# A change to a kernel

A Trainium2 kernel in raw Bass. Each change is traced through the code before it is run; then its result is given, and at the end why.

## The inputs

From the reference program:

~~~python
D_MODEL = 1024
BATCH = 1
SEQ = 256
DEPTH = 1
CHUNK = 64
CONV_K = 4
GDN_HEADS = D_MODEL // 128
GDN_DK = 128
GDN_DV = 128
GDN_QK = GDN_HEADS * GDN_DK
GDN_V = GDN_HEADS * GDN_DV
GDN_CONV_CH = 2 * GDN_QK + GDN_V
SSD_P = 64
SSD_HEADS = D_MODEL // SSD_P
SSD_G = 2
SSD_N = 128
SSD_INNER = SSD_HEADS * SSD_P
SSD_BC = SSD_G * SSD_N
SSD_CONV_CH = SSD_INNER + 2 * SSD_BC
MIX_WIDTH = GDN_V + SSD_INNER
IN_WIDTH = GDN_CONV_CH + GDN_V + 2 * GDN_HEADS + SSD_INNER + SSD_CONV_CH + SSD_HEADS
N_EXPERTS = 32
TOP_K = 4
D_FF = D_MODEL
SWIGLU_ALPHA = 1.702
SWIGLU_LIMIT = 7.0
EXPERT_BLOCK = 128
EPS = 1e-6
_first_inputs = first_inputs
_narrow_inputs = first_inputs
NSA_HEADS = 8
NSA_KV_GROUPS = 2
NSA_HEADS_PER_GROUP = NSA_HEADS // NSA_KV_GROUPS
NSA_HEAD_DIM = 64
CMP_BLOCK = 32
CMP_STRIDE = 16
CMP_RATIO = CMP_BLOCK // CMP_STRIDE
CMP_HIDDEN = 256
SLC_BLOCK = 64
SLC_TOPK = 16
WINDOW = 512
Q_BLOCK = 128
GLA_HEADS = 4
GLA_KEY_DIM = 64
GLA_VAL_DIM = 128
GLA_RANK = 16
def setup_inputs(seed=0):
    out = dict(first_inputs(seed))
    for name, value in second_inputs(seed + 1).items():
        if name != "x":
            out[name + "_2"] = value
    return out
def setup_inputs(seed=0):
    import zlib
    import numpy as np
    out = dict(_drawn_inputs(seed))
    spreads = {}
    factors = {'ssd_d': 8.0,
     'g_mix_2': 8.0,
     'cmp_pos_k_2': 38.218,
     'cmp_w1_k_2': 4.803,
     'cmp_b1_k_2': 64.0,
     'cmp_w2_k_2': 4.559,
     'cmp_b2_k_2': 64.0,
     'cmp_pos_v_2': 33.275,
     'cmp_b1_v_2': 33.64,
     'cmp_b2_v_2': 33.611,
     'gla_b_a_2': 8.0,
     'gla_norm_g_2': 8.0,
     'g_ffn_2': 5.455,
     'b_grp_2': 64.0,
     'b_exp_2': 24.296,
     'g_final_2': 8.287}
    for name, (base, spread) in spreads.items():
        noise = np.random.default_rng([zlib.crc32(name.encode()), seed]).standard_normal(out[name].shape)
        drawn = base * np.exp(spread * noise) if base else spread * noise
        out[name] = jnp.asarray(drawn.astype(out[name].dtype))
    for name, factor in factors.items():
        out[name] = (out[name] * factor).astype(out[name].dtype)
    return out
~~~

## The kernel

This version passes the check below. Parts that the changes do not touch are left out, as marked.

~~~python
import concourse.bass as bass
from concourse import mybir
from contextlib import ExitStack
import math
F32 = mybir.dt.float32
I32 = mybir.dt.int32
ALU = mybir.AluOpType
ACT = mybir.ActivationFunctionType
X_AXIS = mybir.AxisListType.X
P = 128
D = 1024
T = 2
KD = D // P
# ... lines 14 to 17 left out
NE = 32
# ... lines 19 to 24 left out
        self.eng, self.sem, self.n = eng, sem, 0
# ... lines 26 to 30 left out
GH, SH, SP_ = 8, 16, 64
C_GZ, C_BA, C_SZ, C_XBC, C_DT = 3072, 4096, 4112, 5136, 6672
def program(nc, a, out):
    V, A, G, M = nc.vector, nc.scalar, nc.gpsimd, nc.tensor
# ... lines 35 to 38 left out
    def sem(name):
        if cleared:
            given.append(cleared.pop(0))
        else:
            made.append(ctx.enter_context(nc.semaphore(name)))
            given.append(made[-1])
        return given[-1]
# ... lines 46 to 61 left out
    ident = sb("ident", [P, P])
    tri_le = sb("tri_le", [P, P])
    tri_lt = sb("tri_lt", [P, P])
    ones = sb("ones", [P, P])
    small = sb("small", [P, 512])
    NL = 7
# ... lines 68 to 76 stand in the diff
    def ar(at, *dims):
        n = math.prod(dims)
        assert at + n <= 25600, (at, dims)
        v = arena[:, at:at + n]
        if len(dims) == 1:
            return v
        names = "abcd"[:len(dims)]
        pat = f"p ({' '.join(names)}) -> p {' '.join(names)}"
        return v.rearrange(pat, **dict(zip(names, dims)))
    def banks(b, n, *dims):
        v = ps[:, b:b + n, :].rearrange("p a b -> p (a b)")
        names = "abcd"[:len(dims)]
        return v.rearrange(f"p ({' '.join(names)}) -> p {' '.join(names)}", **dict(zip(names, dims)))
    x_res = ar(0, T, D)
    mix = ar(2048, T, 2 * D)
    c_v, c_a, c_g = Chain(V, sem("vector_order")), Chain(A, sem("scalar_order")), Chain(G, sem("gpsimd_order"))
    def vv(ins):
        return c_v(ins)
    def aa(ins):
        return c_a(ins)
    def gg(ins):
        return c_g(ins)
    def bcast(ap, n):
        return ap.unsqueeze(len(ap.shape)).to_broadcast(list(ap.shape) + [n])
    def rep(ap, n):
        return ap.unsqueeze(1).to_broadcast([ap.shape[0], n] + list(ap.shape[1:]))
# ... lines 103 to 105 left out
    pick, quarter, fold2 = folds[:, 0:36], folds[:, 36:40], folds[:, 40:76]
    tmp2 = folds[:, 76:76 + 2 * NE].rearrange("p (t e) -> p t e", t=T)
    eps_t, eps128_t = small[:, 510:511], small[:, 511:512]
    def cols(w, c0, n=512):
        return w[:, c0:c0 + n].rearrange("(k p) n -> p k n", p=P)
# ... lines 111 to 113 left out
    class Ring:
# ... lines 115 to 117 left out
        def add(self, src, shape, released, s):
            before = self.newest.get(s)
            arrivals = 32 if isinstance(src, list) else 16
            if before is not None:
                arrivals += self.chunks[before][4]
            self.newest[s] = len(self.chunks)
            self.chunks.append((src, shape, released, s, arrivals, before))
        def last_uses(self):
            return [(s, *self.chunks[n][2]) for s, n in sorted(self.newest.items(), key=lambda item: item[1])]
        def load(self, sp, upto):
            while self.sent < min(upto, len(self.chunks)):
# ... lines 129 to 131 left out
                if isinstance(src, list):
                    for i in range(2):
                        sp.dma_start(slot(s, k, w)[64 * i:64 * i + 64], src[i]).then_inc(self.full[s], 16)
                else:
                    sp.dma_start(slot(s, k, w), src).then_inc(self.full[s], 16)
                self.sent += 1
        def take(self, pe):
            _, (k, w), _, s, arrivals, _ = self.chunks[self.used]
            pe.wait_ge(self.full[s], arrivals)
            self.used += 1
            return slot(s, k, w)
    w_in, ada_w = a["w_in"][0], a["ada_w"][0]
    ra = Ring("pre1")
# ... lines 145 to 154 stand in the diff
        ra.add(cols(w_in, 512 * j), (KD, 512), (s_gunit, 4 * j + 4), j % 3)
    for j in range(2):
        ra.add(cols(w_in, C_GZ + 512 * j), (KD, 512), (s_gunit, 24 + 2 * j + 2), j)
    s_wout = sem("w_out_chunk_multiplied")
    def add_late(j, s):
        ra.add(cols(ada_w, 512 * j), (KD, 512), (s_ada, j + 1), s)
    def add_out(k, n, released, s):
        ra.add(a["w_out"][0][1024 * k:1024 * k + 1024, 512 * n:512 * n + 512]
# ... lines 163 to 173 left out
    hT = ar(12288, KD, T * P)
    xbcT = ar(14336, 12, T * P)
    convw = sb("convw", [P, 36 * 4 + 12 + 8])
    heads = small[:, 0:64]
    wsm = ar(6144, KD, 32)
    rowsA, rowsB = ar(17408, P), ar(17536, P)
    cond = sb("cond", [P, KD, 32])
# ... lines 181 to 187 left out
    s_const = sem("constants_ready")
    s_rows = sem("parameter_rows_loaded")
    s_small = sem("small_parameters_loaded")
    s_x = sem("x_loaded")
    s_rowc = sem("modulation_rows_loaded")
    s_first = sem("first_transposes")
    s_cw = sem("condition_and_parameter_columns_ready")
    s_hk = sem("modulated_features_ready")
    s_cz = sem("condition_columns_cleared")
    s_part = sem("modulation_sums_taken")
    s_comb = sem("modulation_chunk_ready")
# ... lines 199 to 204 stand in the diff
            for g in range(4):
                last = M.matmul(ps[32 * g:32 * g + 32, bank, :], cond[:, 2 * g + r, :], w[:, 2 * g + r, :],
                                start=(r == 0), stop=(r == 1))
        last.then_inc(s_ada, 1)
    sm = small[:, 96:160].rearrange("p (t c) -> p t c", t=T)
    soft = small[:, 160:208].rearrange("p (t c) -> p t c", t=T)
    dec = small[:, 208:256].rearrange("p (t c) -> p t c", t=T)
    beta = small[:, 256:272].rearrange("p (t c) -> p t c", t=T)
    negA = small[:, 272:296]
    tmp24 = small[:, 296:344].rearrange("p (t c) -> p t c", t=T)
    s_conv = sem("ssd_unit_taken")
    s_act = sem("ssd_convolved")
# ... lines 217 to 225 stand in the diff
        else:
            vv(V.tensor_scalar(dst(u), src, w[3], convw[:, bias0 + u:bias0 + u + 1], ALU.mult, ALU.add))
        for s in (1, 2, 3):
            ins = V.scalar_tensor_tensor(dst(u)[:, s:T * P], src[:, 0:T * P - s], w[3 - s], dst(u)[:, s:T * P],
                                         ALU.mult, ALU.add)
            if s < 3:
                vv(ins)
            else:
                ins.then_inc(taken, 1)
    with nc.Block() as block:
        @block.sync
        def _(sp):
# ... lines 238 to 252 left out
            sp.dma_start(wsm[:, :, 16:32], cols(w_in, C_DT, 16)).then_inc(s_small, 16)
            ra.load(sp, 12)
        @block.gpsimd
        def _(pool):
            gg(G.memset(ident[:, :], 0.0))
            G.memset(cond[:, :, :], 0.0).then_inc(s_cz, 1)
            gg(G.affine_select(out=ident[:, :], in_=ident[:, :], compare_op=ALU.not_equal, fill=1.0,
                               base=0, pattern=[[-1, P]], channel_multiplier=1))
            gg(G.memset(eps_t, EPS))
            G.memset(ones[:, :], 1.0).then_inc(s_const, 1)
            gg(G.memset(eps128_t, EPS * P))
            gg(G.memset(tri_le[:, :], 1.0))
            gg(G.memset(tri_lt[:, :], 1.0))
            gg(G.affine_select(out=tri_le[:, :], in_=tri_le[:, :], compare_op=ALU.is_ge, fill=0.0,
                               base=0, pattern=[[1, P]], channel_multiplier=-1))
            gg(G.affine_select(out=tri_lt[:, :], in_=tri_lt[:, :], compare_op=ALU.is_gt, fill=0.0,
# ... lines 269 to 276 stand in the diff
                gg(G.affine_select(out=m, in_=m, compare_op=ALU.is_ge, fill=0.0, base=-b,
# ... lines 278 to 284 stand in the diff
                               pattern=[[-1, P]], channel_multiplier=1))
# ... lines 286 to 354 stand in the diff
                act.wait_ge(s_ada, i + 1)
                if i >= 2:
                    act.wait_ge(s_comb, i - 1)
                A.activation(early_parts[i % 2], ps[:, 4 + i % 2, :], ACT.Copy).then_inc(s_part, 1)
            act.wait_ge(s_first, 1)
            aa(A.activation(acol, ps[:, 7, 0:32], ACT.Copy))
            act.wait_ge(s_cz, 1)
            A.activation(cond[:, :, 0], acol[:, 0:8], ACT.Silu).then_inc(s_cw, 1)
            act.wait_ge(s_const, 1)
            take_sums(0)
            act.wait_ge(s_x, 16)
            for t in range(T):
# ... lines 367 to 390 stand in the diff
            vv(V.reciprocal(rstd, rstd))
            dve.wait_ge(s_x, 16)
            for t in range(T):
                V.tensor_scalar(hn[:, t, :], x_res[:, t, :], rstd[:, t:t + 1], None, ALU.mult).then_inc(s_h, 1)
            bias = acol[:, 8:24].rearrange("p (m k) -> p m k", m=2)
            for half in range(2):
                dve.wait_ge(s_cw, 1)
                dve.wait_ge(s_comb, 2 * half + 2)
# ... lines 399 to 415 stand in the diff
            vv(V.tensor_scalar(soft, soft, 0.0, None, ALU.max))
            dve.wait_ge(s_sp, 1)
            vv(V.tensor_tensor(soft, soft, tmp24, ALU.add))
            vv(V.scalar_tensor_tensor(dec, soft, -1.0, rep(negA, T), ALU.mult, ALU.mult))
# ... lines 420 to 423 left out
    qkvT = ar(6144, 24, T * P)
# ... lines 425 to 450 left out
    s_gconv = sem("gdn_unit_taken")
# ... lines 452 to 459 left out
    GB = 3
    with nc.Block() as block:
# ... lines 462 to 552 left out
        def _(act):
# ... lines 554 to 598 left out
            for q in range(2):
                A.activation(rsT[:, 8 * q:8 * q + 8, :], rsT[:, 8 * q:8 * q + 8, :], ACT.Ln,
                             bias=(eps128_t, eps_t)[q]).then_inc(s_ln, 1)
# ... lines 602 to 609 left out
        def _(dve):
# ... lines 611 to 613 left out
            def pair_exponents(t, q):
# ... lines 615 to 618 left out
                for h in range(8):
                    ins = V.scalar_tensor_tensor(dmat[:, 8 * q + h, :], ps[:, 6 + h // 4, (h % 4) * P:(h % 4 + 1) * P],
# ... lines 621 to 626 left out
            def operands(t):
# ... lines 628 to 632 left out
                for g in range(2):
                    ins = V.tensor_tensor(abc[:, 8 * g:8 * g + 8, :], dmat[:, 8 * g:8 * g + 8, :],
                                          rep(cbT[:, g, :], 8), ALU.mult)
                ins.then_inc(s_m3, 1)
            def outputs(t):
                vv(V.tensor_tensor(sqh, xh, bcast(heads[:, 48:64], SP_), ALU.mult))
                dve.wait_ge(s_y3, t + 1)
                ins = V.tensor_tensor(yb, ysq, banks(6, 2, 1024), ALU.add)
# ... lines 641 to 648 left out
                V.tensor_tensor(yb, yb, mix[:, t, D:2 * D], ALU.mult).then_inc(s_yg, 1)
            def normed(t):
# ... lines 651 to 653 left out
                    dve.wait_ge(s_p3, 16)
                vv(V.tensor_tensor(yb, yb, sng, ALU.mult))
# ... lines 656 to 662 stand in the diff
                if u in (1, 13):
                    take_groups(t)
# ... lines 665 to 676 left out
    over = [s for s in made if s not in [c_v.sem, c_a.sem, c_g.sem, s_ada, s_wout, s_part, s_comb, s_unit, s_gunit] + ra.full]
    W = 12288
    SETS = ([ar(W + 1024 * i, GH, P) for i in range(8)], [slab(3 + i // 4, 1024 * (i % 4), GH, P) for i in range(8)])
    Lm, Xi, Yi, LM, Q1, qkd, kx, Ug = [(SETS[0][i], SETS[1][i]) for i in range(8)]
# ... lines 681 to 713 left out
    s_L = sem("gdn_L_ready")
    s_kxt = sem("gdn_keys_taken")
# ... lines 716 to 722 stand in the diff
    s_yt = sem("gdn_inverse_transpose_taken")
    s_q1 = sem("gdn_level_product")
    s_q1t = sem("gdn_level_product_taken")
    s_dd = sem("gdn_level_correction")
    s_upd = sem("gdn_inverse_updated")
# ... lines 728 to 833 left out
    class ExpertLoads:
# ... lines 835 to 841 left out
        def load(self, sp, item, j):
            src, k, w = self.chunks(item + j // self.count)[j % self.count]
# ... lines 844 to 891 left out
    def gather_half(x_tok, onehot, half, bank, ready):
# ... lines 893 to 897 left out
        last.then_inc(ready, 1)
# ... lines 899 to 902 left out
    STEPS = [(lv, t, g) for lv in range(1, NL) for t in range(T) for g in range(2)]
    NSTEP = len(STEPS)
    BESIDE = {0: [("mt", 0)], 1: [("sum", 4)], 2: [("spread", 4), ("sum", 5)], 3: [("spread", 5)], 4: [("mt", 1)],
              5: [("out", 0, 0)], 7: [("out", 0, 1)], 8: [("sum", 6)], 9: [("spread", 6), ("sum", 7)], 10: [("spread", 7)],
              11: [("out", 1, 0)], 13: [("out", 1, 1)], 14: [("sum", 8)], 15: [("spread", 8), ("sum", 9)], 16: [("spread", 9)],
              17: [("sum", 10)], 18: [("spread", 10), ("sum", 11)], 19: [("spread", 11)]}
    def cell(b, h):
# ... lines 910 to 919 stand in the diff
            sp.dma_start(gng, row_everywhere(a["gdn_norm_g"][0])).then_inc(s_gn, 16)
            ra.load(sp, 20)
# ... lines 922 to 931 left out
            loads1.load_first(sp, [(2, s_ada, 12), (3, s_mixg, 2), (4, s_mixg, 2), (5, s_mixg, 2), (0, s_wout, 7), (1, s_wout, 8), (6, s_h2, 2), (7, s_lp, 2)])
        @block.gpsimd
        def _(pool):
            for s in over:
# ... lines 936 to 943 stand in the diff
                if lv == 1:
# ... lines 945 to 952 stand in the diff
                if i in (11, 15):
                    tz = i // 4 - 2
                    pool.wait_ge(s_gn, 16)
                    zz = mix[:, tz, 0:D].rearrange("p (h m) -> p h m", h=GH)
                    G.tensor_tensor(zz, zz, rep(gng, GH), ALU.mult).then_inc(s_zg, 1)
# ... lines 958 to 962 left out
        def _(pe):
# ... lines 964 to 969 left out
            def decay_columns(t, b):
                for g in range(2):
                    last = M.matmul(ps[:, b + g, :], tri_le[:, :], bcast(dec[:, t, 4 * g:4 * g + 4], P), start=False, stop=True,
                                    skip_group_check=True)
                last.then_inc(s_grow, 1)
            def per_head(b, fn):
                for h in range(GH):
                    lhsT, rhs = fn(h)
                    last = M.matmul(cell(b, h), lhsT, rhs)
                return last
            def transpose_heads(b, c0, t):
                for h in range(GH):
                    last = M.transpose(cell(b, h), qkvT[:, c0 + h, toks(t)], ident[:, :])
                return last
# ... lines 984 to 991 stand in the diff
                last = M.matmul(ps[:, 7, 16 * t + 8:16 * t + 16], ones[:, :], dec[:, t, 0:8])
            last.then_inc(s_gam, 1)
# ... lines 994 to 996 left out
            per_head(2, lambda h: (qkvT[:, 8 + h, toks(0)], qkvT[:, 8 + h, toks(0)])).then_inc(s_gkk, 1)
            pe.wait_ge(s_gx, 1)
            transpose_heads(6, 8, 0).then_inc(s_kT, 1)
            per_head(4, lambda h: (qkvT[:, 8 + h, toks(0)], qkvT[:, h, toks(0)])).then_inc(s_gqk, 1)
# ... lines 1001 to 1003 left out
            pe.wait_ge(s_L, 1)
# ... lines 1005 to 1008 left out
            per_head(4, lambda h: (qkvT[:, 8 + h, toks(1)], qkvT[:, 8 + h, toks(1)])).then_inc(s_gkk, 1)
# ... lines 1010 to 1014 left out
            transpose_inverse(6, 0)
            pe.wait_ge(s_yt, 1)
# ... lines 1017 to 1022 stand in the diff
                    pe.wait_ge(s_yt, t + 1)
                else:
                    pe.wait_ge(s_upd, i - 3)
                if lv < NL - 1:
                    pe.wait_ge(s_lm, 3 + i)
                if i >= 2:
                    pe.wait_ge(s_q1t, i - 1)
                if i < 2:
# ... lines 1031 to 1038 stand in the diff
            def corrections(i):
                lv, t, g = STEPS[i]
                pe.wait_ge(s_q1t, i + 1)
                if i >= 2:
                    pe.wait_ge(s_upd, i - 1)
                else:
                    pe.wait_ge(s_kxt, 2)
# ... lines 1046 to 1059 stand in the diff
                kind, j = piece[0], piece[1]
                if kind == "mt":
                    if j == 0:
# ... lines 1063 to 1173 left out
        def _(act):
# ... lines 1175 to 1177 left out
            A.activation(eg, gam, ACT.Exp).then_inc(s_ge, 1)
            A.activation(gdk, gdk, ACT.Exp).then_inc(s_ge, 1)
            act.wait_ge(s_grow, 1)
# ... lines 1181 to 1209 stand in the diff
            take_product(0)
            for i in range(NSTEP):
                if i + 1 < NSTEP:
                    take_product(i + 1)
                for piece in BESIDE.get(i, ()):
# ... lines 1215 to 1218 left out
                    elif piece[0] == "sum":
                        j = piece[1]
                        act.wait_ge(s_ada, j + 1)
# ... lines 1222 to 1224 left out
            A.activation(Ug[0][:, 0:4, :], four(0), ACT.Copy).then_inc(s_u0t, 1)
# ... lines 1226 to 1239 left out
            for t in range(T):
                act.wait_ge(s_h2T, t + 1)
                for k2 in range(2):
                    A.activation(h2T[:, 4 * k2:4 * k2 + 4, t * P:(t + 1) * P], four((2, 6)[t] + k2), ACT.Copy).then_inc(s_h2Tt, 1)
                act.wait_ge(s_lp, t + 1)
                A.activation(lgp[:, t, :], ps[:, 4 + 2 * t, 0:P], ACT.Copy).then_inc(s_lpt, 1)
            for t in range(T):
                act.wait_ge(s_nm, t + 1)
                A.activation(gate_of[:, t, 0:NE], lg[:, t, :], ACT.Exp, bias=nm[:, t:t + 1]).then_inc(s_el, 1)
        @block.vector
        def _(dve):
            def lower(t, b):
                dve.wait_ge(s_E, t + 1)
                dve.wait_ge(s_gkk, t + 1)
                for h in range(GH):
                    last = V.scalar_tensor_tensor(Lm[t][:, h, :], cell(b, h), beta[:, t, h:h + 1], Q1[t][:, h, :], ALU.mult, ALU.mult)
# ... lines 1256 to 1262 stand in the diff
            def queries(t, b):
                dve.wait_ge(s_gqk, t + 1)
                V.tensor_tensor(qkd[t], banks(b, 2, GH, P), Q1[t], ALU.mult).then_inc(s_qk, 1)
# ... lines 1266 to 1268 left out
            V.tensor_tensor(gdk, sums[:, :, 1, :], gam, ALU.subtract).then_inc(s_gx, 1)
# ... lines 1270 to 1272 left out
            V.tensor_tensor(kx[0], banks(6, 2, GH, P), bcast(gdk[:, 0, :], P), ALU.mult).then_inc(s_kxt, 1)
# ... lines 1274 to 1279 left out
            V.tensor_tensor(kx[1], banks(2, 2, GH, P), bcast(beg, P), ALU.mult).then_inc(s_kxt, 1)
# ... lines 1281 to 1284 left out
            vv(V.tensor_tensor(qdT, qdT, qkvT[:, 0:8, P:2 * P], ALU.mult))
            def take_part(n, t, b, done):
                dve.wait_ge(s_wout, done)
                at = slice(512 * n, 512 * n + 512)
                vv(V.tensor_tensor(wo_t, ps[:, b, :], mods[:, 0, at], ALU.mult))
# ... lines 1290 to 1311 stand in the diff
                        dve.wait_ge(s_comb, j + 1)
                        m, half = divmod(j - 4, 2)
                        part = mods[:, m, 512 * half:512 * half + 512]
# ... lines 1315 to 1326 left out
            V.tensor_copy(Ug[0][:, 4:8, :], four(1)).then_inc(s_u0t, 1)
# ... lines 1328 to 1381 left out
    def experts(loads, x_tok):
# ... lines 1383 to 1402 left out
        with nc.Block() as block:
# ... lines 1404 to 1423 left out
            def _(pe):
                def scatter():
                    for t in range(T):
                        for j in range(2):
                            last = M.matmul(ps[:, 2 * t + j, :], GT[halves[j], t, :], y2[halves[j], :], start=False, stop=False,
                                            skip_group_check=True)
# ... lines 1430 to 1585 left out
    S = (ar(B + 3072, 1024), ar(B + 4096, 1024))
# ... lines 1587 to 1610 left out
    NH, NG, DH, NCB = 8, 2, 64, 15
# ... lines 1612 to 1660 left out
    UNITS = [(0, 1, 0), (0, 2, 0), (0, 0, 0), (1, 0, 0), (1, 1, 0), (1, 1, 1), (1, 2, 0), (1, 2, 1)]
    NU = len(UNITS)
    LAST = {2: 0, 7: 1}
    def shape_of(n):
        t, br, half = UNITS[n]
# ... lines 1666 to 1668 left out
    def heads_of(n):
        t, br, half = UNITS[n]
# ... lines 1671 to 1678 left out
    LH, LK, LV, LR, SUB = 4, 64, 128, 16, 16
# ... lines 1680 to 1773 left out
    with nc.Block() as block:
# ... lines 1775 to 1844 left out
        def _(pe):
# ... lines 1846 to 1855 left out
            def queries_by_keys(n):
                t, br, half = UNITS[n]
                k, Lk = shape_of(n)
                b0 = 2 * (n % 2)
                for g, c, r, at, _ in heads_of(n):
                    rows = slice(DH * r, DH * r + DH)
# ... lines 1862 to 1864 left out
                for r in range(2):
                    if br == 0:
                        dst, mask = ps[:, b0 + r, 0:4 * DH], cm[:, t, :, :].rearrange("p a b -> p (a b)")
                    else:
                        dst, mask = scores(n)[:, r, :, Lk - P:Lk], rep(caus, k)
                    last = M.matmul(dst, ident[:, :], mask, start=False, stop=True, skip_group_check=True)
                last.then_inc(s_sc, 1)
            def transposes(n):
                t, br, half = UNITS[n]
# ... lines 1874 to 1884 left out
            def values(n):
                t, br, half = UNITS[n]
# ... lines 1887 to 2035 left out
            for i in range(NSUB):
# ... lines 2037 to 2040 left out
                for h in range(LH):
# ... lines 2042 to 2044 left out
                    if i < HALF:
                        dst = ps[:, 4 + h % 2, 256 * hp + SUB * i:256 * hp + SUB * i + SUB]
                    else:
                        dst = ps[:, 2 + h % 2, P * hp + SUB * i - P:P * hp + SUB * i - P + SUB]
# ... lines 2049 to 2146 left out
        def _(act):
            taken = [0]
# ... lines 2149 to 2153 left out
            def exponentials(n):
                k, Lk = shape_of(n)
                act.wait_ge(s_mx, n + 1)
                src = scores(n)
                for g, c, r, at, place in heads_of(n):
                    last = A.activation(S[n % 2][:, place * Lk:(place + 1) * Lk], src[:, r, at, :], ACT.Exp,
                                        bias=nmax[:, k * r + at:k * r + at + 1], scale=DH ** -0.5,
# ... lines 2161 to 2273 left out
        def _(dve):
# ... lines 2275 to 2334 left out
            for kv in range(2):
                for g in range(NG):
                    for i in range(2):
                        rows = slice(DH * i, DH * i + DH)
                        tokens = cT2[rows, 2 * kv + g, :].rearrange("p (m j i) -> p m j i", j=8, i=2)
                        for jh in range(2):
                            dst = Fc[rows, kv, 8 * jh:8 * jh + 8, 16 * g:16 * g + NCB].rearrange("p j n -> p n j")
                            pos_ = rep(posT[rows, 16 * kv + 8 * jh:16 * kv + 8 * jh + 8], NCB)
                            ins = V.tensor_tensor(dst, tokens[:, jh:jh + NCB, :, i], pos_, ALU.add)
# ... lines 2344 to 2348 left out
            for n, (t, br, half) in enumerate(UNITS):
# ... lines 2350 to 2357 left out
                elif n == 7:
# ... lines 2359 to 2368 left out
                    for hp in range(2):
                        ins = V.tensor_tensor(bex[:, hp, :].rearrange("p (n s) -> p n s", s=SUB),
# ... lines 2371 to 2414 left out
            for i in range(NSUB):
# ... lines 2416 to 2419 left out
                for hp in range(2):
                    at = 256 - SUB * (i + 1) + keys.start
                    ins = V.scalar_tensor_tensor(kt[:, hp, keys], b_[:, hp, keys], refs[:, hp, i:i + 1],
# ... lines 2423 to 2662 left out
~~~

## The check

Each version is built for the chip and then run in the instruction-level simulator with its race detector on. The run must end, and the outputs must be finite and agree with the reference within bounds. A version can fail by a data race, a semaphore race, a deadlock, NaN or inf, wrong values, a read of memory that it has not written, or a refusal by the build. The simulator fills memory that was never written with NaN and refuses most reads of bytes that still belong to an earlier tile.

## Change 1, to the kernel above

~~~diff
--- before.py
+++ after.py
@@ -68,9 +68,6 @@
     masks = sb("masks", [P, NL + 3, P])
     neg_u = masks[:, NL, :]
     pos_l = masks[:, NL + 1, :]
-    HB = P // 2
-    BLOCKS = (slice(0, HB), slice(HB, P))
-    ident2 = masks[:, NL - 1, 0:HB]
     gng = masks[:, NL + 2, :]
     arena = sb("arena", [P, 25600])
     ps = ctx.enter_context(nc.psum_tensor("ps", [P, 8, 512], F32))
@@ -145,10 +142,17 @@
     s_ada = sem("ada_chunk_multiplied")
     s_unit = sem("ssd_projection_ready")
     s_gunit = sem("gdn_projection_ready")
-    for i, j in enumerate((0, 2, 1, 3)):
-        ra.add(cols(ada_w, 512 * j), (KD, 512), (s_ada, i + 1), i)
-    for j in range(3):
+    def add_early(i):
+        ra.add(cols(ada_w, 512 * (0, 2, 1, 3)[i]), (KD, 512), (s_ada, i + 1), i)
+    def add_xbc(j):
         ra.add(cols(w_in, C_XBC + 512 * j), (KD, 512), (s_unit, 4 * j + 4), (4, 5, 0)[j])
+    add_early(0)
+    add_early(1)
+    add_xbc(0)
+    add_xbc(1)
+    add_early(2)
+    add_early(3)
+    add_xbc(2)
     for j in range(2):
         ra.add(cols(w_in, C_SZ + 512 * j), (KD, 512), (s_unit, 12 + 2 * j + 2), 1 + j)
     for j in range(6):
@@ -199,6 +203,14 @@
     s_ss = sem("squares_summed")
     s_h = sem("normed_ready")
     s_hTt = sem("normed_transposed_taken")
+    s_xh = sem("second_features_taken")
+    s_nr = sem("narrow_products_ready")
+    s_npt = sem("narrow_parts_taken")
+    def unit_bank(u):
+        return ps[:, (2, 3, 0, 1)[u % 4] if u < 8 else 6 + u % 2, T * P * (u // 4 % 2 if u < 8 else u // 2 % 2):][:, 0:T * P]
+    def gate_bank(u):
+        return ps[:, (4, 5, 2, 3)[u - 12], :]
+    narrow_parts = ar(17408, T * P)
     def modulation_sums(pe, cond, bank):
         w = ra.take(pe)
         for r in range(2):
@@ -217,9 +229,8 @@
     s_zt = sem("ssd_gate_taken")
     s_sm = sem("narrow_taken")
     s_sp = sem("softplus_steps")
-    def conv_unit(dve, u, nbanks, dst, tap0, bias0, ready, taken, taps, bank0=0):
+    def conv_unit(dve, u, src, dst, tap0, bias0, ready, taken, taps):
         dve.wait_ge(ready, u + 1)
-        src = ps[:, (u + bank0) % nbanks, 0:T * P]
         w = [convw[:, tap0 + k * taps + u:tap0 + k * taps + u + 1] for k in range(4)]
         if bias0 is None:
             vv(V.tensor_scalar(dst(u), src, w[3], None, ALU.mult))
@@ -269,8 +280,7 @@
                                base=0, pattern=[[1, P]], channel_multiplier=-1))
             gg(G.memset(masks[:, 0:NL + 1, :], 0.0))
             gg(G.memset(pos_l, 0.0))
-            gg(G.tensor_tensor(ident2, ident[:, 0:HB], ident[:, HB:P], ALU.add))
-            for lv in range(NL - 1):
+            for lv in range(NL):
                 b = 1 << lv
                 m = masks[:, lv, :].rearrange("p (n j) -> p n j", j=2 * b)
                 gg(G.memset(m[:, :, 0:b], 1.0))
@@ -278,7 +288,6 @@
                                    pattern=[[-2 * b, P // (2 * b)], [0, 2 * b]], channel_multiplier=1))
                 gg(G.affine_select(out=m, in_=m, compare_op=ALU.is_ge, fill=0.0, base=2 * b - 1,
                                    pattern=[[2 * b, P // (2 * b)], [0, 2 * b]], channel_multiplier=-1))
-                gg(G.tensor_tensor(masks[:, lv, 0:HB], masks[:, lv, 0:HB], masks[:, lv, HB:P], ALU.add))
             gg(G.affine_select(out=neg_u, in_=neg_u, compare_op=ALU.is_ge, fill=-BIG, base=0,
                                pattern=[[1, P]], channel_multiplier=-1))
             gg(G.affine_select(out=pos_l, in_=pos_l, compare_op=ALU.is_gt, fill=BIG, base=0,
@@ -286,69 +295,87 @@
             gg(G.tensor_tensor(pick[:, 0:32], ident[:, 0:32], ident[:, 32:64], ALU.add))
             gg(G.tensor_tensor(pick[:, 0:32], pick[:, 0:32], ident[:, 64:96], ALU.add))
             gg(G.tensor_tensor(pick[:, 0:32], pick[:, 0:32], ident[:, 96:128], ALU.add))
-            gg(G.tensor_copy(pick[:, 32:36], pick[:, 0:4]))
+            G.tensor_copy(pick[:, 32:36], pick[:, 0:4]).then_inc(s_const, 1)
             gg(G.tensor_tensor(fold2, ident[:, 0:36], ident[:, 64:100], ALU.add))
             for g in range(4):
                 gg(G.memset(quarter[:, g:g + 1], 0.0))
                 gg(G.memset(quarter[32 * g:32 * g + 32, g:g + 1], 1.0))
         @block.tensor
         def _(pe):
-            def early_sums(i):
-                modulation_sums(pe, cond, 4 + i % 2)
+            def spread(i):
                 pe.wait_ge(s_part, i + 1)
                 for q in range(4):
                     last = M.matmul(ps[:, 7 - i // 2, 4 * (i % 2) + q:4 * (i % 2) + q + 1],
                                     early_parts[i % 2][:, q * P:(q + 1) * P], ones[:, 0:1])
                 last.then_inc(s_comb, 1)
+            def half_unit(u, w, half):
+                for k in range(4 * half, 4 * half + 4):
+                    if u == 0:
+                        pe.wait_ge(s_hk, k + 1)
+                    last = M.matmul(unit_bank(u), w[:, k, (u % 4) * P:(u % 4 + 1) * P], hT[:, k, :], start=(k == 0 and not 4 <= u < 8),
+                                    stop=(k == KD - 1), skip_group_check=True)
+                if half:
+                    last.then_inc(s_unit, 1)
             pe.wait_ge(s_const, 1)
             pe.wait_ge(s_rowc, 48)
             M.transpose(ps[:, 7, 0:32], rowsC[0:32, :], ident[0:32, 0:32]).then_inc(s_first, 1)
             pe.wait_ge(s_cw, 1)
-            early_sums(0)
+            modulation_sums(pe, cond, 4)
+            spread(0)
             for t in range(T):
                 pe.wait_ge(s_h, t + 1)
                 for k in range(KD):
                     last = M.transpose(ps[:, k // 2, (k % 2) * 256 + t * P:(k % 2) * 256 + (t + 1) * P],
                                        hn[:, t, k * P:(k + 1) * P], ident[:, :])
             last.then_inc(s_first, 1)
-            early_sums(1)
-            early_sums(2)
-            early_sums(3)
-            for j in range(3):
-                w = ra.take(pe)
-                for c in range(4):
-                    u = 4 * j + c
-                    if u >= 8:
-                        pe.wait_ge(s_conv, u - 7)
-                    if u == 3:
-                        pe.wait_ge(s_cw, 3)
-                    for k in range(KD):
-                        if u == 0 and k == 4:
-                            pe.wait_ge(s_rows, 48)
-                            M.transpose(ps[:, 7, 64:160], rowsA[0:96, :], ident[0:96, 0:96])
-                            M.transpose(ps[:, 7, 160:220], rowsB[0:60, :], ident[0:60, 0:60]).then_inc(s_first, 1)
-                        if u == 0:
-                            pe.wait_ge(s_hk, k + 1)
-                        last = M.matmul(ps[:, (u + 4) % 8, 0:T * P], w[:, k, c * P:(c + 1) * P], hT[:, k, :],
-                                        start=(k == 0), stop=(k == KD - 1))
-                    last.then_inc(s_unit, 1)
+            modulation_sums(pe, cond, 5)
+            spread(1)
+            w = [ra.take(pe), None]
+            pe.wait_ge(s_xh, 2)
+            for u in range(8):
+                if u == 2:
+                    pe.wait_ge(s_hk, 4)
+                if u == 4:
+                    pe.wait_ge(s_rows, 48)
+                    M.transpose(ps[:, 7, 64:160], rowsA[0:96, :], ident[0:96, 0:96])
+                    M.transpose(ps[:, 7, 160:220], rowsB[0:60, :], ident[0:60, 0:60]).then_inc(s_first, 1)
+                    w[1] = ra.take(pe)
+                half_unit(u, w[u // 4], 0)
+                if u == 6:
+                    modulation_sums(pe, cond, 4)
+            spread(2)
+            modulation_sums(pe, cond, 5)
+            spread(3)
+            for u in range(8):
+                half_unit(u, w[u // 4], 1)
+            pe.wait_ge(s_cw, 3)
+            w = ra.take(pe)
+            for u in range(8, 12):
+                half_unit(u, w, 0)
+                half_unit(u, w, 1)
+            pe.wait_ge(s_small, 16 * 7)
+            pe.wait_ge(s_conv, 7)
+            for r in range(2):
+                for g in range(4):
+                    last = M.matmul(ps[32 * g:32 * g + 32, 0, 0:T * P], wsm[:, 4 * r + g, :], hT[:, 4 * r + g, :],
+                                    start=(r == 0), stop=(r == 1))
+            last.then_inc(s_nr, 1)
             for n in range(2):
                 w = ra.take(pe)
                 for t in range(T):
                     u = 12 + 2 * n + t
-                    pe.wait_ge(s_conv, u - 7)
+                    if n:
+                        pe.wait_ge(s_conv, 5 + t)
                     for k in range(KD):
-                        last = M.matmul(ps[:, (u + 4) % 8, :], hT[:, k, t * P:(t + 1) * P], w[:, k, :],
-                                        start=(k == 0), stop=(k == KD - 1))
+                        last = M.matmul(gate_bank(u), hT[:, k, t * P:(t + 1) * P], w[:, k, :], start=(k == 0), stop=(k == KD - 1))
                     last.then_inc(s_unit, 1)
-            pe.wait_ge(s_small, 16 * 7)
-            for t in range(T):
-                u = 16 + t
-                pe.wait_ge(s_conv, u - 7)
-                for k in range(KD):
-                    last = M.matmul(ps[:, (u + 4) % 8, 0:32], hT[:, k, t * P:(t + 1) * P], wsm[:, k, :],
-                                    start=(k == 0), stop=(k == KD - 1))
-                last.then_inc(s_unit, 1)
+                if n == 0:
+                    pe.wait_ge(s_conv, 8)
+                    pe.wait_ge(s_const, 2)
+                    pe.wait_ge(s_npt, 1)
+                    for t in range(T):
+                        last = M.matmul(ps[:, 1, NE * t:NE * t + NE], narrow_parts[:, t * P:(t + 1) * P], pick[:, 0:NE])
+                    last.then_inc(s_nr, 1)
         @block.scalar
         def _(act):
             def take_sums(i):
@@ -367,24 +394,30 @@
                 A.activation(hn[:, t, :], x_res[:, t, :], ACT.Square, accum_out=ss[:, t:t + 1]).then_inc(s_ss, 1)
             act.wait_ge(s_ss, 2)
             A.activation(rstd, ss, ACT.Sqrt, bias=eps_t, scale=1.0 / D).then_inc(s_ss, 1)
+            act.wait_ge(s_first, 2)
+            for r in range(2):
+                A.activation(hT[:, 4 + 2 * r:6 + 2 * r, :], ps[:, 2 + r, :].rearrange("p (k n) -> p k n", k=2), ACT.Copy).then_inc(s_xh, 1)
             take_sums(1)
-            take_sums(2)
-            take_sums(3)
             act.wait_ge(s_first, 3)
             A.activation(convw[:, 0:96], ps[:, 7, 64:160], ACT.Copy).then_inc(s_cw, 1)
             A.activation(convw[:, 96:156], ps[:, 7, 160:220], ACT.Copy).then_inc(s_cw, 1)
+            take_sums(2)
+            take_sums(3)
             for u in range(12):
                 act.wait_ge(s_conv, u + 1)
                 A.activation(xbcT[:, u, :], xbcT[:, u, :], ACT.Silu).then_inc(s_act, 1)
+            act.wait_ge(s_nr, 1)
+            A.activation(narrow_parts, ps[:, 0, 0:T * P], ACT.Copy).then_inc(s_npt, 1)
             for u in range(12, 16):
+                if u == 14:
+                    act.wait_ge(s_sm, 3)
+                    aa(A.activation(beta, sm[:, :, 0:8], ACT.Sigmoid))
+                    aa(A.activation(tmp24, tmp24, ACT.Exp))
+                    aa(A.activation(negA, heads[:, 24:48], ACT.Exp))
+                    A.activation(tmp24, tmp24, ACT.Ln, bias=1.0).then_inc(s_sp, 1)
                 act.wait_ge(s_unit, u + 1)
                 n, t = divmod(u - 12, 2)
-                A.activation(mix[:, t, D + 512 * n:D + 512 * n + 512], ps[:, (u + 4) % 8, :], ACT.Silu).then_inc(s_zt, 1)
-            act.wait_ge(s_sm, 3)
-            aa(A.activation(beta, sm[:, :, 0:8], ACT.Sigmoid))
-            aa(A.activation(tmp24, tmp24, ACT.Exp))
-            aa(A.activation(negA, heads[:, 24:48], ACT.Exp))
-            A.activation(tmp24, tmp24, ACT.Ln, bias=1.0).then_inc(s_sp, 1)
+                A.activation(mix[:, t, D + 512 * n:D + 512 * n + 512], gate_bank(u), ACT.Silu).then_inc(s_zt, 1)
         @block.vector
         def _(dve):
             dve.wait_ge(s_ss, 3)
@@ -399,17 +432,20 @@
                 mc, at = shift_scale[:, half, :, :], slice(4 * half, 4 * half + 4)
                 vv(V.tensor_tensor(mc, ps[:, 7 - half, 0:8].rearrange("p (m k) -> p m k", m=2), bias[:, :, at], ALU.add))
                 vv(V.scalar_tensor_tensor(mc[:, 1, :], mc[:, 1, :], 1.0, acol[:, 24 + 4 * half:28 + 4 * half], ALU.add, ALU.mult))
-                dve.wait_ge(s_first, 2)
+                if half:
+                    dve.wait_ge(s_xh, 2)
+                else:
+                    dve.wait_ge(s_first, 2)
                 for q in range(4):
                     k = 4 * half + q
-                    V.tensor_scalar(hT[:, k, :], ps[:, k // 2, (k % 2) * 256:(k % 2) * 256 + 256], mc[:, 1, q:q + 1], mc[:, 0, q:q + 1],
-                                    ALU.mult, ALU.add).then_inc(s_hk, 1)
+                    src = hT[:, k, :] if half else ps[:, k // 2, (k % 2) * 256:(k % 2) * 256 + 256]
+                    V.tensor_scalar(hT[:, k, :], src, mc[:, 1, q:q + 1], mc[:, 0, q:q + 1], ALU.mult, ALU.add).then_inc(s_hk, 1)
             dve.wait_ge(s_cw, 3)
             for u in range(12):
-                conv_unit(dve, u, 8, lambda v: xbcT[:, v, :], 96, 144, s_unit, s_conv, 12, bank0=4)
-            dve.wait_ge(s_unit, 18)
+                conv_unit(dve, u, unit_bank(u), lambda v: xbcT[:, v, :], 96, 144, s_unit, s_conv, 12)
+            dve.wait_ge(s_nr, 2)
             for t in range(T):
-                V.tensor_copy(sm[:, t, :], ps[:, 4 + t, 0:32]).then_inc(s_sm, 1)
+                V.tensor_copy(sm[:, t, :], ps[:, 1, NE * t:NE * t + NE]).then_inc(s_sm, 1)
             dve.wait_ge(s_sm, 2)
             vv(V.tensor_tensor(soft, sm[:, :, 8:32], rep(heads[:, 0:24], T), ALU.add))
             V.scalar_tensor_tensor(tmp24, soft, -1.0, soft, ALU.mult, ALU.min).then_inc(s_sm, 1)
@@ -656,7 +692,7 @@
                 vv(V.tensor_tensor(mix[:, t, D:2 * D].rearrange("p (g n) -> p g n", g=2),
                                    yb.rearrange("p (g n) -> p g n", g=2), bcast(gss, 512), ALU.mult))
             for u in range(24):
-                conv_unit(dve, u, GB, lambda v: qkvT[:, v, :], 0, None, s_gunit, s_gconv, 24)
+                conv_unit(dve, u, ps[:, u % GB, 0:T * P], lambda v: qkvT[:, v, :], 0, None, s_gunit, s_gconv, 24)
                 t = u // 12
                 if u in (0, 12):
                     pair_exponents(t, 0)
@@ -716,7 +752,6 @@
     s_qk = sem("gdn_query_products_taken")
     s_qm = sem("gdn_query_products_masked")
     s_Ut = sem("gdn_values_taken")
-    s_lc = sem("gdn_L_blocks_aligned")
     s_lm = sem("gdn_masked_L_ready")
     s_xi = sem("gdn_inverse_started")
     s_xt = sem("gdn_inverse_transposed")
@@ -910,10 +945,6 @@
         return ps[:, b + h // 4, (h % 4) * P:(h % 4 + 1) * P]
     def four(b):
         return ps[:, b, :].rearrange("p (h m) -> p h m", h=4)
-    def four_blocks(b):
-        return ps[:, b, 0:4 * HB].rearrange("p (h m) -> p h m", h=4)
-    def diagonal(m, g):
-        return m[:, 4 * g:4 * g + 4, 0:HB]
     with nc.Block() as block:
         @block.sync
         def _(sp):
@@ -936,8 +967,7 @@
                 pool.sem_clear(s)
             for t in range(T):
                 pool.wait_ge(s_L, t + 1)
-                pool.wait_ge(s_lc, t + 1)
-                G.tensor_tensor(LM[t][:, :, 0:HB], Lm[t][:, :, HB:P], rep(masks[:, 0, 0:HB], GH), ALU.mult).then_inc(s_lm, 1)
+                G.tensor_tensor(LM[t], Lm[t], rep(masks[:, 0, :], GH), ALU.mult).then_inc(s_lm, 1)
             for i, (lv, t, g) in enumerate(STEPS):
                 if lv == NL - 1:
                     break
@@ -945,8 +975,8 @@
                     pool.wait_ge(s_xi, t + 1)
                 else:
                     pool.wait_ge(s_q1, i - 3)
-                G.tensor_tensor(diagonal(LM[t], g), Lm[t][:, 4 * g:4 * g + 4, HB:P],
-                                rep(masks[:, lv, 0:HB], 4), ALU.mult).then_inc(s_lm, 1)
+                G.tensor_tensor(LM[t][:, 4 * g:4 * g + 4, :], Lm[t][:, 4 * g:4 * g + 4, :],
+                                rep(masks[:, lv, :], 4), ALU.mult).then_inc(s_lm, 1)
                 if i in (3, 7):
                     pool.wait_ge(s_qk, i // 4 + 1)
                     G.tensor_tensor(qkd[i // 4], qkd[i // 4], rep(tri_le[:, :], GH), ALU.mult).then_inc(s_qm, 1)
@@ -984,8 +1014,7 @@
             def transpose_inverse(b, t):
                 pe.wait_ge(s_xi, t + 1)
                 for h in range(GH):
-                    for blk in BLOCKS:
-                        last = M.matmul(ps[blk, b, h * HB:(h + 1) * HB], Xi[t][blk, h, 0:HB], ident[blk, blk])
+                    last = M.transpose(cell(b, h), Xi[t][:, h, :], ident[:, :])
                 last.then_inc(s_xt, 1)
             for t in range(T):
                 M.matmul(ps[:, 7, 16 * t:16 * t + 8], tri_le[:, :], dec[:, t, 0:8])
@@ -1017,6 +1046,7 @@
             per_head(6, lambda h: (qkvT[:, 8 + h, toks(1)], qkvT[:, h, toks(1)])).then_inc(s_gqk, 1)
             pe.wait_ge(s_L, 2)
             transpose_inverse(4, 1)
+            HB = P // 2
             def first_product(i):
                 lv, t, g = STEPS[i]
                 if i < 4:
@@ -1031,8 +1061,7 @@
                     pe.wait_ge(s_Ut, 2)
                 for h in range(4 * g, 4 * g + 4):
                     if lv < NL - 1:
-                        for blk in BLOCKS:
-                            last = M.matmul(ps[blk, i % 2, (h % 4) * HB:(h % 4 + 1) * HB], LM[t][blk, h, 0:HB], Yi[t][blk, h, 0:HB])
+                        last = M.matmul(ps[:, i % 2, (h % 4) * P:(h % 4 + 1) * P], LM[t][:, h, :], Yi[t][:, h, :])
                     else:
                         last = M.matmul(ps[0:HB, i % 2, (h % 4) * HB:(h % 4 + 1) * HB], Lm[t][HB:P, h, 0:HB], Yi[t][HB:P, h, HB:P])
                 last.then_inc(s_q1, 1)
@@ -1046,14 +1075,12 @@
                     pe.wait_ge(s_yt, 2)
                 for h in range(4 * g, 4 * g + 4):
                     if lv < NL - 1:
-                        for blk in BLOCKS:
-                            last = M.matmul(ps[blk, 2 + i % 2, (h % 4) * HB:(h % 4 + 1) * HB], Xi[t][blk, h, 0:HB], Q1[t][blk, h, 0:HB])
+                        last = M.matmul(ps[:, 2 + i % 2, (h % 4) * P:(h % 4 + 1) * P], Xi[t][:, h, :], Q1[t][:, h, :])
                     else:
                         last = M.matmul(ps[0:HB, 2 + i % 2, (h % 4) * HB:(h % 4 + 1) * HB], Xi[t][0:HB, h, 0:HB], Q1[t][0:HB, h, 0:HB])
                 if lv < NL - 1:
                     for h in range(4 * g, 4 * g + 4):
-                        for blk in BLOCKS if lv < NL - 2 else BLOCKS[0:1]:
-                            last = M.matmul(ps[blk, 4 + i % 2, (h % 4) * HB:(h % 4 + 1) * HB], Q1[t][blk, h, 0:HB], Xi[t][blk, h, 0:HB])
+                        last = M.matmul(ps[:, 4 + i % 2, (h % 4) * P:(h % 4 + 1) * P], Q1[t][:, h, :], Xi[t][:, h, :])
                 last.then_inc(s_dd, 1)
             chunk = {}
             def beside(piece):
@@ -1181,29 +1208,26 @@
             A.activation(Q1[0], banks(0, 2, GH, P), ACT.Abs).then_inc(s_ab, 1)
             act.wait_ge(s_ab, 1)
             A.activation(Q1[0], Q1[0], ACT.Exp, scale=-1.0).then_inc(s_E, 1)
-            def align_blocks(t):
-                act.wait_ge(s_L, t + 1)
-                A.activation(Lm[t][0:HB, :, HB:P], Lm[t][0:HB, :, 0:HB], ACT.Copy).then_inc(s_lc, 1)
-            align_blocks(0)
             act.wait_ge(s_gr1, 1)
             A.activation(qdT, banks(2, 2, GH, P), ACT.Exp, scale=-1.0).then_inc(s_qd, 1)
             act.wait_ge(s_grow, 2)
             A.activation(Q1[1], banks(2, 2, GH, P), ACT.Abs).then_inc(s_ab, 1)
             act.wait_ge(s_ab, 2)
             A.activation(Q1[1], Q1[1], ACT.Exp, scale=-1.0).then_inc(s_E, 1)
-            align_blocks(1)
-            for t in range(T):
-                act.wait_ge(s_xt, t + 1)
-                A.activation(Yi[t][:, :, 0:HB], banks(6 - 2 * t, 1, GH, HB), ACT.Copy).then_inc(s_yt, 1)
+            act.wait_ge(s_xt, 1)
+            A.activation(Yi[0], banks(6, 2, GH, P), ACT.Copy).then_inc(s_yt, 1)
+            act.wait_ge(s_xt, 2)
+            A.activation(Yi[1], banks(4, 2, GH, P), ACT.Copy).then_inc(s_yt, 1)
             def take_product(i):
                 lv, t, g = STEPS[i]
                 act.wait_ge(s_q1, i + 1)
                 if i in (0, 2):
                     act.wait_ge(s_qk, t + 1)
                 if lv < NL - 1:
-                    A.activation(diagonal(Q1[t], g), four_blocks(i % 2), ACT.Copy).then_inc(s_q1t, 1)
+                    A.activation(Q1[t][:, 4 * g:4 * g + 4, :], four(i % 2), ACT.Copy).then_inc(s_q1t, 1)
                 else:
-                    A.activation(diagonal(Q1[t], g)[0:HB], four_blocks(i % 2)[0:HB], ACT.Copy).then_inc(s_q1t, 1)
+                    A.activation(Q1[t][0:P // 2, 4 * g:4 * g + 4, 0:P // 2],
+                                 ps[0:P // 2, i % 2, 0:2 * P].rearrange("p (h m) -> p h m", h=4), ACT.Copy).then_inc(s_q1t, 1)
             def take_mixed(n, t, half):
                 act.wait_ge(s_mT, n)
                 A.activation(mixT[:, 8 * half:8 * half + 8, t * P:(t + 1) * P], banks(6, 2, KD, P), ACT.Copy).then_inc(s_mTt, 1)
@@ -1256,7 +1280,7 @@
                 last.then_inc(s_L, 1)
             def start_inverse(t):
                 dve.wait_ge(s_lm, t + 1)
-                V.tensor_tensor(Xi[t][:, :, 0:HB], rep(ident2, GH), LM[t][:, :, 0:HB], ALU.subtract).then_inc(s_xi, 1)
+                V.tensor_tensor(Xi[t], rep(ident[:, :], GH), LM[t], ALU.subtract).then_inc(s_xi, 1)
             def values(t, b):
                 dve.wait_ge(s_vT, t + 1)
                 V.tensor_tensor(Ug[t], banks(b, 2, GH, P), bcast(beta[:, t, :], P), ALU.mult).then_inc(s_Ut, 1)
@@ -1290,22 +1314,18 @@
                 return V.tensor_tensor(x_res[:, t, at], x_res[:, t, at], wo_t, ALU.add)
             dve.wait_ge(s_yt, 2)
             dve.wait_ge(s_p6, 16)
+            HB = P // 2
             outs = 0
             for i, (lv, t, g) in enumerate(STEPS):
                 dve.wait_ge(s_dd, i + 1)
-                x, y, change = diagonal(Xi[t], g), diagonal(Yi[t], g), four_blocks(2 + i % 2)
+                y, x = Yi[t][:, 4 * g:4 * g + 4, :], Xi[t][:, 4 * g:4 * g + 4, :]
                 if lv < NL - 1:
-                    rows = slice(0, P if lv < NL - 2 else HB)
-                    vv(V.tensor_tensor(x[rows], x[rows], four_blocks(4 + i % 2)[rows], ALU.subtract))
-                if lv < NL - 2:
-                    V.tensor_tensor(y, y, change, ALU.subtract).then_inc(s_upd, 1)
-                elif lv == NL - 2:
-                    vv(V.tensor_tensor(y[0:HB], y[0:HB], change[0:HB], ALU.subtract))
-                    V.tensor_tensor(Yi[t][HB:P, 4 * g:4 * g + 4, HB:P], y[HB:P], change[HB:P], ALU.subtract).then_inc(s_upd, 1)
-                    dve.wait_ge(s_upd, i + 1)
-                    vv(V.memset(y[HB:P], 0.0))
+                    vv(V.tensor_tensor(x, x, four(4 + i % 2), ALU.subtract))
+                    V.tensor_tensor(y, y, four(2 + i % 2), ALU.subtract).then_inc(s_upd, 1)
                 else:
-                    V.tensor_scalar(Yi[t][0:HB, 4 * g:4 * g + 4, HB:P], change[0:HB], -1.0, None, ALU.mult).then_inc(s_upd, 1)
+                    corner = Yi[t][0:HB, 4 * g:4 * g + 4, HB:P]
+                    V.tensor_tensor(corner, corner, ps[0:HB, 2 + i % 2, 0:2 * P].rearrange("p (h m) -> p h m", h=4),
+                                    ALU.subtract).then_inc(s_upd, 1)
                 for piece in BESIDE.get(i, ()):
                     if piece[0] == "spread":
                         j = piece[1]
~~~

### Trace

1. Hunks in order.
- `HB`, `BLOCKS`, `ident2` removed.
- Ring order becomes early0, early1, xbc0, xbc1, early2, early3, xbc2 (slots 0,1,4,5,2,3,0).
- New `s_xh`, `s_nr`, `s_npt`, `unit_bank`, `gate_bank`, `narrow_parts = ar(17408, T * P)`.
- `conv_unit` takes `src`.
- Pool: masks for `range(NL)`, unfolded; `pick` copy increments `s_const`.
- PE: units split into K halves; narrow product in banks 0, 1; gates in banks 4, 5, 2, 3.
- ACT: banks 2, 3 copied to `hT[:, 4:8]`; `convw` copies moved; narrow copy; softplus block at u == 14.
- DVE: half 1 scales `hT` in place; `sm` read from bank 1.
- GDN inverse: `s_lc`, `align_blocks` removed; full 128-wide operands.

2. Ring. PE takes: early0, early1, xbc0, xbc1 (u == 4), early2 (u == 6), early3, xbc2, two gate chunks. This matches the add order. xbc2 reuses slot 0, released by `(s_ada, 1)`, the first `modulation_sums`. `s_ada` still counts 1..4 for i = 0..3.

3. `unit_bank`. u=0..3: banks 2, 3, 0, 1, columns 0:256. u=4..7: same banks, columns 256:512. u=8: bank 6, 8//2%2=0; u=9: bank 7, 0; u=10: bank 6, 256; u=11: bank 7, 256.

4. Written-bits. u=0 starts bank 2, u=4 has `start=False`. The Trainium skill, PSUM — Partial Sum Buffer, says a first matmul clears the bits of the whole bank, and a later one without the flag overwrites where bits are clear. So u=4, k=0 overwrites columns 256:512 and k=1..7 add; u=0 at k=4..7 finds its bits set. No start reaches banks 0..3 in between. In bank 6, u=8 completes before u=10 starts; only bits are cleared. Values hold.

5. Overwriting the transposes. Banks 2, 3: `pe.wait_ge(s_xh, 2)` precedes u=0. Banks 0, 1: DVE reads them for k=0..3, and `pe.wait_ge(s_hk, 4)` stands at u == 2 (u=0 also waits `s_hk` 1..4). DVE half 1 waits `s_xh >= 2` before the in-place scale. Closed.

6. Early cycle? `spread(1)` needs `s_part` 2, from `take_sums(1)`, after `s_first >= 2` and `s_ada >= 2`, both earlier on PE. `s_hk` 1..4 needs `s_comb >= 2`, given by `spread(1)`. `spread(2)` needs `take_sums(2)`, behind `s_first >= 3` (u == 4) and `s_ada >= 3` (u == 6), both earlier. `s_hk` 5..8 needs `spread(3)`, which precedes half 1 of u=0. No cycle. Bank 4 is rewritten after `spread(1)` waited `s_part >= 2`, bank 5 likewise.

7. Bank 7 and 6 reuse. DVE's read of `ps[:, 7, 0:8]` precedes `s_hk` 1; the u == 4 transposes follow that wait. ACT's `convw` reads are covered by `pe.wait_ge(s_cw, 3)` before u=8. DVE's read of bank 6 precedes `s_hk` 5. The `s_cw` count: Silu 1, copies 2 and 3, unchanged.

8. Do PE and DVE meet in one bank? Half 1 runs u=0..7 without waits after u=0. u=0 ends, `s_unit` becomes 1, and `conv_unit(dve, 0, ...)` reads `ps[:, 2, 0:256]` with four instructions. PE goes on through u=1, 2, 3 and then writes u=4 into `ps[:, 2, 256:512]`, all 128 partitions. Waits on PE between u=0 and u=4: none (`if u == 0: pe.wait_ge(s_hk, k + 1)` only). The old `pe.wait_ge(s_conv, u - 7)` is gone, and the first `s_conv` wait is `pe.wait_ge(s_conv, 7)`, after u=11. DVE's waits are `s_cw >= 3` and `s_unit >= 1`, both satisfied before u=4. So nothing orders the DVE read of bank 2 against the PE write of bank 2. The same page states that a TensorE write and a VectorE read on one bank and quadrant collide even at disjoint columns, and that PSUM is to be guarded by bank, not by address. This is an unordered bank conflict.

9. The same pattern elsewhere: conv u=1 (bank 3) against PE u=5, u=2 (bank 0) against u=6, u=3 (bank 1) against u=7. Conv u=8 reads bank 6 columns 0:256 after `s_unit >= 9` while PE writes u=10 into bank 6 columns 256:512, with a `start=True` and no wait; u=9 against u=11 in bank 7. For u=8, PE needs only the eight matmuls of u=9 before it enters bank 6, while DVE may still be working through earlier units. In the passing code each unit had its own bank, `(u + 4) % 8`, and reuse waited on `s_conv`.

10. Narrow path. Bank 0 holds u=2 and u=6; `s_conv >= 7` covers both. Column groups `ps[32g:32g+32, 0, 0:256]` lie in separate quadrants; `wsm[:, k, :]` is [128, 32]. Bank 1 (u=3, u=7) waits `s_conv >= 8`; `pick` waits `s_const >= 2`. `s_const` is incremented by Pool only, by `ones` then by the copy. `narrow_parts` covers 17408..17664, that is `rowsA` and `rowsB`. PE read those at u == 4, and ACT has waited `s_first >= 3`. Closed.

11. Late cycle? ACT narrow copy needs `s_conv` 12 and `s_nr` 1; then `s_npt` releases PE, `s_nr` becomes 2, DVE fills `sm`, `s_sm` reaches 3, ACT passes u == 14. PE n=1 waits `s_conv` 5 and 6 for banks 2 (u=0, 4) and 3 (u=1, 5). Banks 4, 5 were freed by `s_part` 4 at `spread(3)`. `s_unit` ends at 16; ACT's highest wait is 16. No deadlock.

12. Masks. lv=6: b=64, groups of 128, `memset(m[:, :, 0:64], 1.0)` then two selects; index 6 is within `masks[:, 0:NL + 1]` and no longer aliases `ident2`. The `fold2` instruction follows the unchained copy, reads `ident`, writes `folds[:, 40:76]`, disjoint from `pick`.

13. GDN inverse. `transpose_inverse` now writes two banks (6, 7 and 4, 5). Bank 7 earlier held `gam` sums and `transpose_heads(6, ...)`; the waits before `transpose_inverse(6, 0)` are left out. `pe.wait_ge(s_yt, 1)` precedes `per_head(6, ...)`. `Xi`, `Yi`, `LM` are written whole before use. At lv=6, `corner` subtracts from the upper-right block of `Yi`, zero from the transpose of a block-lower `Xi` masked at 2-blocks and untouched by levels up to 5. `HB` is redefined in the PE and DVE blocks; ACT uses `P // 2`; a use in left-out lines cannot be seen. Removing `s_lc` drops one entry from the semaphore handout, whose users are left out.

14. Weighing. No deadlock, unwritten read or wrong value follows from the printed lines. The unordered accesses of steps 8 and 9 exist on every schedule: DVE reads one half of a bank while PE may write the other half. They touch disjoint bytes, so the result depends on the detector counting bank conflicts. The first met is conv u=0 on bank 2 against unit 4. The forecast is a PSUM bank conflict reported as a data race.

Verdict before the run: it fails with a data race (chance of passing: 27 in 100).

### Result

The version failed with a data race.

~~~text
PsumBankConflict: PSUM bank conflict (core 0): PE WRITE(ps) and the earlier DVE READ(ps) both use PSUM bank 2, partitions 0-31, and nothing orders them: the earlier instruction is DVE instruction #18 and engine PE is only synchronized with DVE instructions through #15.
Prior Instruction I-536 : DVE TensorScalarPtr wait:S[vector_order]>=7 out=[dt.float32@arena_set+14338:[[25600, 128], [1, 254]]] in=[dt.float32@ps_set+1024:[[4096, 128], [1, 254]], dt.float32@convw_set+108:[[164, 128], [1, 1]], dt.float32@arena_set+14338:[[25600, 128], [1, 254]]] op0=AluOpType.mult reverse0=False op1=AluOpType.add reverse1=False apply_transpose=False is_tensor_scalar_addr=False is_scalar_tensor_tensor=True is_tensor_tensor_scan=False negate_second_output=False  update:S[vector_order]++1
Current Instruction I-328 :  PE Matmult out=[dt.float32@ps_set+1280:[[4096, 128], [1, 256]]] in=[dt.float32@arena_set+13312:[[25600, 128], [1, 256]], dt.float32@ring_set+22528:[[24576, 128], [1, 128]]] start_tensor_calc=False stop_tensor_calc=False tile_size=(128, 128) tile_position=(0, 0) 
~~~

## Trying a fix

Step 8 found it: DVE #18 is unit 0's `conv_unit` read of bank 2 (`ps_set+1024`), and I-328 is PE writing unit 4 at `ps_set+1280`. DVE must wait until both units of a bank are complete; step 9's pairs in banks 3, 0, 1, 6 and 7 need it too.

~~~diff
--- before.py
+++ after.py
@@ -443,4 +443,8 @@
             dve.wait_ge(s_cw, 3)
             for u in range(12):
+                if u < 4:
+                    dve.wait_ge(s_unit, u + 5)
+                elif u in (8, 9):
+                    dve.wait_ge(s_unit, u + 3)
                 conv_unit(dve, u, unit_bank(u), lambda v: xbcT[:, v, :], 96, 144, s_unit, s_conv, 12)
             dve.wait_ge(s_nr, 2)
~~~

Units 0 to 3 are read only after units 4 to 7 are complete, and units 8 and 9 only after 10 and 11. Every later PE write to banks 0 to 3 waits on `s_conv`. PE reaches `s_unit` 12 without any `s_conv` wait, so the added waits close no cycle, and no count changes. What remains is a second fault hidden behind this one, most likely in the widened inverse, where bank 7's earlier use rests partly on left-out lines. Chance of passing: 80 in 100.

The patched version passed the check.

The run confirms that the printed fault is gone and no second one shows, including the one forecast in the inverse; it was not run on a chip. This cures the fault: a read of units 0 to 3, 8 or 9 now follows its bank partner's last write. It gives up overlap between those reads and PE. "DVE must wait" is too strong: PE waits on `s_conv` before the second halves of units 4 to 7, and before units 10 and 11, would also serve. Such a wait before the first half of one of units 4 to 7 would deadlock, because PE issues those halves before it completes unit 0, and `s_conv` cannot rise before that. The wait for units 8 and 9 was not tested alone.

## Why change 1 failed

The deciding rule comes from the Trainium skill, PSUM — Partial Sum Buffer: two engines on one bank and quadrant collide even at disjoint columns, so accesses are ordered by bank and not by address. Before the change, each of eight consecutive units had its own bank, `(u + 4) % 8`, and reuse waited on `s_conv >= u - 7`.

On a chip, an overlap in time can raise `PSUM_COLLISION` and corrupt the read, at the edge of the overlap even without the error (not run).

The trace in hindsight. The verdict was right. Step 8 decided it and named the pair that was later reported. The result settles the doubt of step 14: the detector counts a bank conflict at disjoint bytes. It also shows that the build accepted the kernel. The conflicts of step 9 were not reported, since the run stopped at the first; the patched version orders them as well. Step 13 (the waits before `transpose_inverse(6, 0)`, the semaphore handout) rested on left-out lines; the patched version keeps those lines and passes the check.

To carry over. When a change packs two matmul outputs into disjoint columns of one PSUM bank, check that the PE write of one output and another engine's access to the other are ordered by a wait, in either direction; disjoint columns in the same quadrant give no protection.
